# A change to a kernel

A Trainium2 kernel in Tile for eight cores. Each change is traced through the code before it is run; then its result is given, and at the end why.

## The inputs

From the reference program:

~~~python
D_MODEL = 2048
BATCH = 1
SEQ = 256
DEPTH = 1
EPS = 1e-6
SSM_D_INNER = 2 * D_MODEL
SSM_HEAD_DIM = 64
SSM_N_HEADS = SSM_D_INNER // SSM_HEAD_DIM
SSM_N_GROUPS = 8
SSM_HEADS_PER_GROUP = SSM_N_HEADS // SSM_N_GROUPS
SSM_D_STATE = 128
SSM_CONV = 4
SSM_CHUNK = 128
SSM_CONV_DIM = SSM_D_INNER + 2 * SSM_N_GROUPS * SSM_D_STATE
SSM_PROJ = SSM_D_INNER + SSM_CONV_DIM + SSM_N_HEADS
GDN_N_HEADS = 16
GDN_HEAD_K = 128
GDN_HEAD_V = 256
GDN_KEY_DIM = GDN_N_HEADS * GDN_HEAD_K
GDN_VAL_DIM = GDN_N_HEADS * GDN_HEAD_V
GDN_CONV = 4
GDN_CHUNK = 64
GDN_CONV_DIM = 2 * GDN_KEY_DIM + GDN_VAL_DIM
GDN_PROJ = GDN_CONV_DIM + GDN_VAL_DIM + 2 * GDN_N_HEADS
N_BRANCHES = 2
GATE_PROJ = N_BRANCHES * D_MODEL
IN_PROJ = SSM_PROJ + GDN_PROJ + GATE_PROJ
PEER_HEADS = 8
PEER_N_KEYS = 128
PEER_N_EXPERTS = PEER_N_KEYS * PEER_N_KEYS
PEER_D_KEY = 256
PEER_HALF = PEER_D_KEY // 2
PEER_TOPK = 16
PEER_TOKEN_BLOCK = 128
kernel_name = "hybrid_ssd_gdn_peer_block"
~~~

The reference program's inputs, by name, type and shape, before any split over the cores:

~~~text
x: bfloat16 [1, 256, 2048]
mix_norm_w: bfloat16 [1, 2048]
w_in: bfloat16 [1, 2048, 26720]
gate_b: bfloat16 [1, 2, 2048]
ssm_conv_w: bfloat16 [1, 4, 6144]
ssm_conv_b: bfloat16 [1, 6144]
ssm_dt_bias: bfloat16 [1, 64]
ssm_a_log: bfloat16 [1, 64]
ssm_d: bfloat16 [1, 64]
ssm_norm_w: bfloat16 [1, 4096]
gdn_conv_w: bfloat16 [1, 4, 8192]
gdn_dt_bias: bfloat16 [1, 16]
gdn_a_log: bfloat16 [1, 16]
gdn_norm_w: bfloat16 [1, 256]
w_branch_ssm: bfloat16 [1, 4096, 2048]
w_branch_gdn: bfloat16 [1, 4096, 2048]
w_out: bfloat16 [1, 2048, 2048]
ffn_norm_w: bfloat16 [1, 2048]
peer_w_q: bfloat16 [1, 2048, 2048]
peer_sub_keys: bfloat16 [1, 8, 2, 128, 128]
peer_u: bfloat16 [1, 16384, 2048]
peer_v: bfloat16 [1, 16384, 2048]
final_norm_w: bfloat16 [2048]
~~~

## The kernel

This version passes the check below. Parts that the changes do not touch are left out, as marked.

~~~python
from concourse import mybir
import concourse.bass as bass
from concourse.masks import make_identity
from concourse.kernels.custom_comms.mesh import (
    tile_mesh_allgather_device,
    tile_mesh_alltoall_device,
)
ACT = mybir.ActivationFunctionType
ALU = mybir.AluOpType
AX = mybir.AxisListType
F32 = mybir.dt.float32
BF16 = mybir.dt.bfloat16
I32 = mybir.dt.int32
U32 = mybir.dt.uint32
GRP = [list(range(8))]
EPS = 1e-6
GB = 10304
def input_shard_spec():
    c8 = ("core_a", "core_b", "hbm")
    return {
        "w_branch_ssm": (None, None, c8),
        "w_branch_gdn": (None, None, c8),
# ... lines 23 to 35 left out
DBG = None
def kernel(tc, ins, outs):
    nc = tc.nc
    V, S, G, T, SY = nc.vector, nc.scalar, nc.gpsimd, nc.tensor, nc.sync
# ... lines 40 to 42 left out
    def dump(name, ap, shape, dt=F32):
        if DBG is not None:
            d = nc.dram_tensor("dbg_" + name, list(shape), dt)
            G.dma_start(out=d[tuple(slice(None) for _ in shape)], in_=ap)
            DBG.append("dbg_" + name)
    from contextlib import ExitStack
    with ExitStack() as es:
        cst = es.enter_context(tc.tile_pool(name="cst", bufs=1))
        wp = es.enter_context(tc.tile_pool(name="wp", bufs=1))
        ur = es.enter_context(tc.tile_pool(name="ur", bufs=2))
        mid_es = ExitStack()
        mid = mid_es.enter_context(tc.tile_pool(name="mid", bufs=1))
        wk = mid_es.enter_context(tc.tile_pool(name="wk", bufs=2))
        ps = es.enter_context(tc.psum_pool(name="ps", bufs=3))
        ps2 = es.enter_context(tc.psum_pool(name="ps2", bufs=2))
        def rsq1(x, src, scale):
            S.activation(x, src, ACT.Sqrt, bias=epst[0:x.shape[0]], scale=scale)
            V.reciprocal(x, x)
        def acc():
            return ps.tile([128, 512], F32, name="acc", tag="acc")
        def ch():
            return ps.tile([128, 512], F32, name="ch", tag="ch")
        def tpb(dt=BF16):
            return ps2.tile([128, 8, 128], dt, name="tpb", tag="tpb")
        def W16(name, slot):
            return wp.tile([128, 8192], BF16, name=name, tag=f"s{slot}")
        ET = mybir.EngineType
# ... lines 70 to 74 left out
        for tt in range(2):
            for hf in range(2):
                SY.dma_start(out=xs[:, tt, hf * 1024:hf * 1024 + 1024], in_=xv[:, tt, hf * 1024:hf * 1024 + 1024])
        warm = wk.tile([128, 512], BF16, name="warm", tag="warm", bufs=1)
        V.memset(warm[:], 0.0)
# ... lines 80 to 82 left out
        epst = cst.tile([128, 1], F32, name="epst")
        V.memset(epst[:], EPS)
        S.preload_act_table(ACT.Sqrt)
        cw = ur.tile([5, 2048], BF16, name="cw", tag="u")
# ... lines 87 to 90 left out
        itm = ur.tile([128, 1024], I32, name="itm", tag="u")
        iv = itm[:].rearrange("p (a b) -> p a b", a=8)
        mwr = iv[0:16, 6, 0:64].bitcast(BF16)
        S.dma_start(out=mwr, in_=ins["mix_norm_w"][0].rearrange("(a b) -> a b", a=16))
        S.dma_start(out=cw[0:4, 0:512].rearrange("p (a c) -> p a c", a=2),
                    in_=gcw[:, 0:4096].rearrange("p (a c) -> p a c", a=2)[:, :, bass.ds(pid * 256, 256)])
        S.dma_start(out=cw[0:4, 512:1024], in_=gcw[:, bass.ds(pid * 512 + 4096, 512)])
        S.dma_start(out=cw[0:4, 1024:1536], in_=scw[:, bass.ds(pid * 512, 512)])
        S.dma_start(out=cw[0:4, 1536:1792].rearrange("p (a c) -> p a c", a=2),
                    in_=scw[:, 4096:6144].rearrange("p (a c) -> p a c", a=2)[:, :, bass.ds(pid * 128, 128)])
        win = ins["w_in"][0].rearrange("(ko p) n -> p ko n", p=128)
        def load_w(cols, t):
            n = sum(w for _, _, w in cols)
            tv = t[:, 0:16 * n].rearrange("p (ko n) -> p ko n", ko=16)
            o = 0
            for base, mul, w in cols:
                for kh in range(2):
                    SY.dma_start(out=tv[:, kh * 8:kh * 8 + 8, o:o + w],
                                 in_=win[:, kh * 8:kh * 8 + 8, bass.ds(pid * mul + base, w)])
                o += w
            return tv
        w_qk = load_w([(GB, 256, 256), (GB + 2048, 256, 256)], W16("w_qk", 0))
        w_x = load_w([(4096, 512, 256), (4096 + 256, 512, 256)], W16("w_x", 2))
        wsm = cst.tile([128, 16, 12], BF16, name="wsm")
# ... lines 115 to 117 left out
        sb12 = cst.tile([128, 12], BF16, name="sb12")
        V.memset(sb12[:], 0.0)
        al10 = cst.tile([128, 10], BF16, name="al10")
# ... lines 121 to 126 left out
        gnw = cst.tile([128, 256], BF16, name="gnw")
# ... lines 128 to 133 left out
        dsk = cst.tile([128, 8], BF16, name="dsk")
        SY.dma_start(out=dsk[:], in_=ins["ssm_d"][0].partition_broadcast(128))
        snw = cst.tile([128, 512], BF16, name="snw")
# ... lines 137 to 139 left out
        ident = cst.tile([128, 128], BF16, name="ident")
        make_identity(nc, ident[:])
        onesf = cst.tile([128, 128], F32, name="onesf")
        V.memset(onesf[:], 1.0)
        maskU = cst.tile([128, 128], BF16, name="maskU")
# ... lines 145 to 151 left out
        tri = cst.tile([128, 128], F32, name="tri")
        G.affine_select(tri[:], onesf[:], pattern=[[1, 128]], compare_op=ALU.is_ge, fill=0.0, base=0, channel_multiplier=-1)
        G.affine_select(maskU[:], maskU[:], pattern=[[1, 128]], compare_op=ALU.is_ge, fill=-30000.0, base=0, channel_multiplier=-1)
        pT = mid.tile([128, 14, 260], BF16, name="pT")
        G.memset(pT[:, :, 0:3], 0.0)
        Mk = mid.tile([128, 7, 128], BF16, name="Mk")
        mixT = cst.tile([128, 16], F32, name="mixT")
        pt = tpb()
# ... lines 160 to 162 left out
        ss = cst.tile([128, 2], F32, name="ss")
        rsB = cst.tile([128, 256], F32, name="rsB")
        cwT = cst.tile([128, 14, 5], F32, name="cwT")
        for tt in range(2):
            for hf in range(2):
                pt = ps.tile([128, 8, 128], BF16, name="xt", tag="acc") if tt else tpb()
                for k in range(8):
                    ko = hf * 8 + k
                    T.transpose(pt[:, k, :], xs[:, tt, ko * 128:(ko + 1) * 128], ident[:])
                if tt or not hf:
                    V.tensor_tensor(xnT[:, hf * 8:hf * 8 + 8, tt * 128:(tt + 1) * 128], pt[:],
                                    mixT[:, hf * 8:hf * 8 + 8].unsqueeze(2).to_broadcast([128, 8, 128]), ALU.mult)
                else:
                    S.activation(xn[:, 0, :], xs[:, 0, :], ACT.Square, accum_out=ss[:, 0:1])
                    for k in range(8):
# ... lines 178 to 182 left out
        dgs = wk.tile([128, 2, 128], F32, name="dgs", tag="dgs", bufs=1)
        for tt in range(2):
            V.tensor_scalar(dgs[:, tt, :], ident[:], ss[:, tt:tt + 1], None, ALU.mult)
        free = {}
        live = {}
        evt = {}
        NB = {"acc": 3, "ch": 3, "tpb": 2, "sc": 4, "wz": 4, "yo": 1, "rr": 1}
        HOP = 0.2
        scr = [None]
        SCR = {"y1": 0, "yo": 2048, "wz": 3072, "y": 5120, "jk": 6144, "xdt": 7168}
        table = [None]
        def al(tag, shape=None, dt=None, bufs=2):
            NB.setdefault(tag, bufs)
            if tag == "acc":
                t = acc()
            elif tag == "ch":
                t = ch()
            elif tag == "tpb":
                t = tpb()
            elif tag in SCR:
                o = SCR[tag] + len(live.get(tag, [])) % bufs * (1024 if dt == F32 else 512)
                t = scr[0][:, o:o + (1024 if dt == F32 else 512)]
                if dt == F32:
                    t = t.bitcast(F32)
                if len(shape) == 3:
                    t = t.rearrange("p (a b) -> p a b", a=shape[1])
            else:
                t = wk.tile(shape, dt, name=tag, tag=tag, bufs=bufs)
            live.setdefault(tag, []).append([True, id(t), t])
            return t
        def fr(*ts):
            for t in ts:
                for l in live.values():
                    for e in l:
                        if e[2] is t:
                            e[0] = False
        def can(tag):
            l = live.get(tag, [])
            nb = NB.get(tag, 2)
            return len(l) < nb or not l[-nb][0]
        class Thr:
            pass
        thr = []
        def spawn(g, at=0.0, pr=1):
            t = Thr()
            t.g, t.ready, t.pr, t.req, t.eng = g, at, pr, None, None
            adv(t)
        def adv(t):
            try:
                t.req = next(t.g)
                if t not in thr:
                    thr.append(t)
            except StopIteration:
                if t in thr:
                    thr.remove(t)
        def st(*eng, a=(), w=(), bg=False, at=0.0):
            return (eng, a, w, bg, at)
        now = [0.0]
        def run():
            while thr:
                best = None
                for t in thr:
                    eng, a, w, bg, at = t.req
                    if any(x not in evt for x in w) or any(not can(x) for x in a):
                        continue
                    s = max([t.ready, at] + [evt[x] + HOP for x in w])
                    if eng:
                        s = max(s, t.ready + (HOP if t.eng != eng[0][0] else 0.0 if t.eng == "PE" else 0.06))
                        s = max(s, free.get(eng[0][0], 0.0))
                        if t.pr and len(eng[0]) > 2 and table[0] != eng[0][2]:
                            s += 1.3
                    key = (s + 0.06 * t.pr, t.pr)
                    if best is None or key < best[0]:
                        best = (key, t, s)
                if best is None:
                    raise RuntimeError("stuck: %s" % [(t.g.__name__, t.req[1], [x for x in t.req[2] if x not in evt]) for t in thr])
                _, t, s = best
                eng, a, w, bg, at = t.req
                now[0] = s
                for e in eng:
                    d = e[1]
                    if len(e) > 2 and table[0] != e[2]:
                        table[0] = e[2]
                        d += 1.28
# ... lines 267 to 269 left out
                if not bg:
                    t.ready = s
                    t.eng = eng[-1][0] if eng else None
                now[0] = s
                adv(t)
        def done(name):
            evt[name] = now[0]
        qk = mid.tile([128, 2, 512], BF16, name="qk")
        vv = mid.tile([128, 2, 512], BF16, name="vv")
        xx = mid.tile([128, 2, 512], BF16, name="xx")
        Bn = mid.tile([128, 128], BF16, name="Bn")
        BT = mid.tile([128, 256], BF16, name="BT")
        CT = mid.tile([128, 256], BF16, name="CT")
        cvt = W16("cvt", 7)
        UT = [None] * 4
        co = {g: cvt[:, n * 1024:n * 1024 + 1024].rearrange("p (a b) -> p a b", a=4) for n, g in enumerate((0, 8, 4))}
        def cslot(n):
            return cvt[:, 3072 + n * 512:3584 + n * 512].bitcast(F32)
        def tile_thr(j, a):
            yield st(("DVE", .34))
            V.tensor_tensor(pT[:, j, 3:259], a[:, 0:256], rsB[:], ALU.mult)
            fr(a)
            dst = BT[:] if j == 12 else CT[:] if j == 13 else co[j // 4 * 4][:, j % 4, :]
            def tap(k):
                return pT[:, j, k:k + 256]
            ca = cslot({12: 8, 13: 9}.get(j, j if j < 4 else j - 2))
            if j >= 8 and j < 12:
                yield st(("DVE", .33))
                V.tensor_scalar(ca, tap(0), cwT[:, j, 0:1], cwT[:, j, 4:5], ALU.mult, ALU.add)
            else:
                yield st(("ACT", .42))
                S.activation(ca, tap(0), ACT.Identity, bias=cwT[:, j, 4:5], scale=cwT[:, j, 0:1])
# ... lines 302 to 307 left out
        def tile_pool(j, a):
# ... lines 309 to 334 left out
        def group_thr(j0):
            for tt in range(2):
# ... lines 337 to 340 left out
                if j0 == 4:
                    yield st(("ACT", .7))
                    for h in range(2):
                        S.mul(vv[:, tt, h * 256:(h + 1) * 256].rearrange("p (a b) -> p a b", a=2), pt[:, h * 2:h * 2 + 2, :], beta[:, tt, h:h + 1])
                else:
                    yield st(("DVE", .34))
                    V.tensor_copy((qk if j0 == 0 else xx)[:, tt, :].rearrange("p (a b) -> p a b", a=4), pt[:, 0:4, :])
                fr(pt)
                done(f"g{j0}{tt}")
        def bn_thr():
            yield st(("PE", .07), a=("tpb",), w=("c12",))
            pt = al("tpb")
            T.transpose(pt[:, 0, :], BT[:, 0:128], ident[:])
            yield st(("DVE", .14))
            V.tensor_copy(Bn[:], pt[:, 0, :])
            fr(pt)
            done("Bn")
        negA = cst.tile([128, 10], F32, name="negA")
        sm = cst.tile([128, 2, 12], F32, name="sm")
        sp = cst.tile([128, 2, 10], F32, name="sp")
        beta = cst.tile([128, 2, 2], F32, name="beta")
        dta = cst.tile([128, 2, 10], F32, name="dta")
        dt3 = wk.tile([128, 3, 32], F32, name="dt3", bufs=1)
        cs = cst.tile([128, 2, 20], F32, name="cs")
        ncs = cst.tile([128, 2, 10], F32, name="ncs")
        rs3 = wk.tile([96, 128], BF16, name="rs3", bufs=1)
        rsr = wk.tile([96, 2, 128], F32, name="rsr", bufs=1)
        rsm = wk.tile([96, 128], BF16, name="rsm", bufs=1)
        ecs = cst.tile([128, 2, 10], F32, name="ecs")
        tend = cst.tile([128, 2, 10], F32, name="tend")
        sel3 = cst.tile([96, 32], BF16, name="sel3")
        dec = mid.tile([128, 2, 10, 128], BF16, name="dec")
        def small_thr():
# ... lines 374 to 412 left out
            for tt, h0, n in ((0, 8, 2), (1, 8, 2), (0, 0, 4), (0, 4, 4), (1, 0, 4), (1, 4, 4)):
                yield st(("PE", .14 * n), a=("ch",))
                R = al("ch")
# ... lines 416 to 425 left out
        def mk_thr():
            yield st(("DVE", .2))
            V.tensor_tensor(xr, ii, jj, ALU.bitwise_xor)
            for k in range(7):
                yield st(("DVE", .45))
                sh = iv[:, 3 + k % 3, :]
                V.tensor_scalar(sh, xr, k, None, ALU.logical_shift_right)
                V.tensor_scalar(Mk[:, k, :], sh, 1, None, ALU.is_equal)
            done("mk")
        gb = cst.tile([128, 2, 2], F32, name="gb")
        skT = cst.tile([128, 2, 128], F32, name="skT")
# ... lines 437 to 449 left out
        LT = mid.tile([128, 4, 128], BF16, name="LT")
        AT = mid.tile([128, 4, 128], BF16, name="AT")
        kdec = mid.tile([128, 2, 128], BF16, name="kdec")
        gq = mid.tile([128, 2, 2, 128], BF16, name="gq")
        rqk = cst.tile([128, 2, 4], F32, name="rqk")
        rkb = cst.tile([128, 2, 2], F32, name="rkb")
        rkbg = cst.tile([128, 2, 2], F32, name="rkbg")
        rqg = cst.tile([128, 2, 2], F32, name="rqg")
        rke = cst.tile([128, 2, 2], F32, name="rke")
        XTs = [None, None]
        def rsq_steps(x, shape):
            a = wk.tile(list(shape), F32, name="rq_a", tag="rqa", bufs=8)
            b = wk.tile(list(shape), F32, name="rq_b", tag="rqb", bufs=8)
            ai = a[:].bitcast(I32)
            V.tensor_scalar(ai, x.bitcast(I32), 1, None, ALU.logical_shift_right)
            V.tensor_scalar(ai, ai, -1.0, float(0x5F3759DF), ALU.mult, ALU.add)
            for it in range(2):
                V.scalar_tensor_tensor(b[:], a[:], -0.5, a[:], ALU.mult, ALU.mult)
                V.tensor_tensor(b[:], b[:], x, ALU.mult)
                V.scalar_tensor_tensor(x if it == 1 else a[:], b[:], 1.5, a[:], ALU.add, ALU.mult)
        def gdn_thr(tt):
            yield st(("ACT", 1.2), w=(f"g0{tt}",), a=("jk",))
# ... lines 472 to 481 left out
            if tt == 0:
                V.tensor_tensor(rke[:, tt, :], rqk[:, tt, 2:4], tend[:, tt, 8:10], ALU.mult)
            else:
                V.tensor_tensor(rkbg[:, tt, :], rkb[:, tt, :], ecs[:, tt, 8:10], ALU.mult)
                V.tensor_tensor(rqg[:, tt, :], rqk[:, tt, 0:2], ecs[:, tt, 8:10], ALU.mult)
            nt = 3 if tt == 0 else 5
            for h in range(2):
                q_ = qk[:, tt, h * 128:(h + 1) * 128]
# ... lines 490 to 495 left out
                if tt == 0:
                    yield st(("ACT", .2), bg=True)
                    S.mul(kdec[:, h, :], k_, rke[:, tt, h:h + 1])
                else:
                    yield st(("ACT", .4))
                    S.mul(nn[:, 3, :], k_, rkbg[:, tt, h:h + 1])
# ... lines 502 to 510 left out
                if tt == 1:
                    yield st(("ACT", .3), bg=True)
                    S.copy(gq[:, h, :, :], pt[:, 3:5, :])
                fr(pt)
                yield st(("PE", .13), a=("ch",), w=(f"d{tt}8",))
# ... lines 516 to 523 left out
            def mkck(k):
                ck = al(f"ck{tt}", [128, 2, 128], BF16, 2)
                V.tensor_tensor(ck[:], L2, Mk[:, k, :].unsqueeze(1).to_broadcast([128, 2, 128]), ALU.mult)
                return ck
            yield st(("DVE", .4), a=(f"ck{tt}",), w=("mk",))
            ck = mkck(0)
            XT = al(f"XT{tt}", [128, 2, 128], BF16, 2)
            X = al(f"X{tt}", [128, 2, 128], BF16, 2)
# ... lines 532 to 541 left out
            for k in range(1, 7):
# ... lines 543 to 565 left out
                if k < 6:
# ... lines 567 to 569 left out
                    X = Xn
# ... lines 571 to 574 left out
                XT = XTn
# ... lines 576 to 578 left out
        h0t = mid.tile([128, 512], BF16, name="h0")
        ysum = [None, None]
        def ssd_thr(tt):
# ... lines 582 to 592 left out
            cb = al("cb", [128, 128], BF16, 2)
            S.copy(cb[:], pcb[:, 0:128])
            fr(pcb)
            scs = []
            for q in range(2):
                yield st(("DVE", .34), a=("sc",), w=(f"d{tt}{q * 4}",))
                sc = al("sc", [128, 4, 128], BF16, 4)
                V.tensor_tensor(sc[:], dec[:, tt, q * 4:q * 4 + 4, :], cb[:].unsqueeze(1).to_broadcast([128, 4, 128]), ALU.mult)
                scs.append(sc)
            fr(cb)
            yield st(("PE", .27), a=("ch",))
# ... lines 604 to 610 left out
            if tt == 0:
                yield st(("DVE", .6), a=("sc",))
                xde = al("sc", [128, 4, 128], BF16, 4)
                xdev = xde[:].rearrange("p a b -> p (a b)").rearrange("p (a b) -> p a b", a=8)
                V.tensor_tensor(xdev, xdt[:], tend[:, 0, 0:8].unsqueeze(2).to_broadcast([128, 8, 64]), ALU.mult)
# ... lines 616 to 620 left out
                yield st(("ACT", .48))
                S.copy(h0t[:], p_h[:])
                fr(p_h)
                done("h0")
            else:
                fr(xdt)
                yield st(("PE", .27), a=("ch",), w=("h0",))
# ... lines 628 to 638 left out
        vn = mid.tile([128, 2, 512], BF16, name="vn")
        S1 = mid.tile([128, 2, 256], BF16, name="S1")
        osum = pT[:].rearrange("p a b -> p (a b)")[:, 0:2048].bitcast(F32).rearrange("p (a b) -> p a b", a=2)
        def scan_thr():
            for tt in range(2):
# ... lines 644 to 661 left out
                if tt == 0:
# ... lines 663 to 666 left out
                    yield st(("ACT", .48))
                    S.copy(S1[:], p_s[:].rearrange("p (a b) -> p a b", a=2))
                    fr(p_s)
                    done("S1")
                spawn(out_thr(tt), now[0])
        def out_thr(tt):
# ... lines 673 to 681 left out
            oss = wk.tile([128, 2], F32, name="oss", bufs=6)
# ... lines 683 to 693 left out
        yT = cst.tile([128, 2, 2, 4, 128], BF16, name="yT")
        yb = {}
        def z_thr(br, tt, a):
# ... lines 697 to 700 left out
            if br == 0:
# ... lines 702 to 706 left out
                oss = wk.tile([128, 2], F32, name="oss", bufs=6)
# ... lines 708 to 714 left out
                V.scalar_tensor_tensor(y[:], y1[:], oss[:, 0:1], snw[:], ALU.mult, ALU.mult)
            else:
                yield st(("DVE", .6), w=(f"og{tt}",), a=("y",))
                y = al("y", [128, 512], BF16, 2)
# ... lines 719 to 733 left out
        gT = cst.tile([128, 2, 2, 256], BF16, name="gT")
        def gate_thr(g, ct, a):
            yield st(("DVE", .34), w=("gb",))
            V.tensor_tensor(a[:, 0:256], a[:, 0:256], rsB[:], ALU.mult)
            yield st(("ACT", .36, "exp"))
            S.activation(gT[:, g, ct, :], a[:, 0:256], ACT.Tanh, bias=gb[:, g, ct:ct + 1], scale=0.5)
            fr(a)
            if ct == 1:
                yield st(("DVE", .2))
                V.tensor_scalar(gT[:, g, :, :], gT[:, g, :, :], 0.5, 0.5, ALU.mult, ALU.add)
        def main_thr():
            def proj(w, wo, j, at):
                yield st(("PE", .264), a=("acc",), at=at)
                a = al("acc")
                for c in range(8):
                    if c:
                        yield st(("PE", .264))
                    for ko in range(c * 2, c * 2 + 2):
                        T.matmul(a[:, 0:256], w[:, ko, wo:wo + 128], xnT[:, ko, :], start=ko == 0, stop=ko == 15)
                return a
            for i in range(4):
                a = yield from proj(w_qk, i * 128, i, 0)
# ... lines 756 to 765 left out
            for i in range(4):
                a = yield from proj(w_x, i * 128, 8 + i, TX[i // 2])
                spawn((tile_thr if i < 2 else tile_pool)(8 + i, a), now[0])
# ... lines 769 to 771 left out
            for i in range(4):
                a = yield from proj(w_v, i * 128, 4 + i, TV)
                spawn(tile_pool(4 + i, a), now[0])
            for q in range(2):
                UT[q] = W16(f"UT{q}", 2 - q)[:].rearrange("p (k e) -> p k e", k=16)
                SY.dma_start_transpose(out=UT[q], in_=ins["peer_u"][0, q * 512:(q + 1) * 512])
            w_gt = load_w([(22624, 256, 256), (24672, 256, 256)], W16("w_gt", 6))
            for br, w, at in ((0, w_zs, TZS), (1, w_zg, TZG)):
                for tt in range(2):
                    yield st(("PE", .264), a=("acc",), at=at)
                    a = al("acc")
                    for c in range(16):
                        if c:
# ... lines 785 to 797 left out
        pt = tpb()
# ... lines 799 to 803 left out
        TX = (26.5, 29.7)
        TSM = 30.0
        TBC = (35.6, 38.6)
        TV = 45.5
        TZS = 52.3
        TZG = 58.7
        TGT = 65.0
# ... lines 811 to 823 left out
        for tt in range(2):
            spawn(gdn_thr(tt), 0, 0)
        for tt in range(2):
            spawn(ssd_thr(tt), 0, 1)
        spawn(scan_thr(), 0, 0)
        run()
        if DBG is not None:
            print({k: round(v, 1) for k, v in evt.items()})
        yall = [yb[br][:].rearrange("p (u r c t) -> p u r c t", u=2, r=8, c=4) for br in range(2)]
        uv = ins["peer_u"][0].rearrange("(i p) d -> i p d", p=128)
        urow = {}
        def stage_ur(i):
            t = ur.tile([128, 2048], BF16, name="u", tag="u")
            SY.dma_start(out=t[:], in_=uv[i])
            urow[i] = t[:]
        ust = []
        def stage(i, gate):
            if not ust:
                ust.append(W16("ust", 6)[:].rearrange("p (a d) -> p a d", a=4))
            urow[i] = ust[0][:, i - 10, :]
            S.copy(urow[i][0:1, 0:1], gate)
            SY.dma_start(out=urow[i], in_=uv[i])
        def load_b(nm, slot):
            tv = W16(nm, slot)[:].rearrange("p (k n) -> p k n", k=32)
            src = ins[nm][0].rearrange("(k p) n -> p k n", p=128)
            for q in range(2):
                SY.dma_start(out=tv[:, q * 16:q * 16 + 16, :], in_=src[:, q * 16:q * 16 + 16, :])
            return tv
        stage_ur(8)
        stage_ur(9)
        wbs = load_b("w_branch_ssm", 7)
        wbg = load_b("w_branch_gdn", 0)
        xres = cst.tile([128, 512], BF16, name="xres")
        wff = cst.tile([64, 512], BF16, name="wff")
        xw = ins["x"][0].rearrange("(u r t) d -> u r t d", u=2, r=8)
        for b in range(4):
            cols = slice(b * 512, (b + 1) * 512)
            for u in range(2):
                SY.dma_start(out=xres[b * 32 + u * 16:b * 32 + u * 16 + 16, :], in_=ins["x"][0][bass.ds(pid * 16 + u * 128, 16), cols])
            SY.dma_start(out=wff[b * 16:(b + 1) * 16, :], in_=ins["ffn_norm_w"][0, cols].partition_broadcast(16))
        itmp = wk.tile([128, 128], I32, name="itmp", bufs=1)
        iob = cst.tile([128, 128], BF16, name="iob")
        G.iota(itmp[:], pattern=[[1, 128]], base=0, channel_multiplier=0)
        V.tensor_copy(iob[:], itmp[:])
        iof16 = cst.tile([128, 16], F32, name="iof16")
        V.tensor_copy(iof16[:], itmp[:, 0:16])
        selz = cst.tile([128, 240], BF16, name="selz")
        V.memset(selz[:], 0.0)
        with nc.allow_low_precision(reason="0/1 sums"):
            V.tensor_reduce(selz[:, 112:128], ident[:].rearrange("p (r c) -> p c r", r=8), AX.X, ALU.add)
            tm16 = wk.tile([64, 16], F32, name="tm16", bufs=1)
            V.tensor_reduce(tm16[:], ident[0:64, 0:64].rearrange("p (r c) -> p c r", r=4), AX.X, ALU.add)
        m64 = cst.tile([64, 64], F32, name="m64")
        V.tensor_scalar(m64[:].rearrange("p (r c) -> p r c", r=4), tm16[:].unsqueeze(1).to_broadcast([64, 4, 16]), 1.0 / 2048, None, ALU.mult)
        selu = cst.tile([128, 2, 64], BF16, name="selu")
        for u in range(2):
            V.tensor_copy(selu[:, u, :].rearrange("p (b t) -> p b t", b=4), ident[:].rearrange("p (b u t) -> p u b t", b=4, u=2)[:, u])
        mid_es.close()
        l8 = es.enter_context(tc.tile_pool(name="l8", bufs=1, reuse_waits="tile"))
        wk = es.enter_context(tc.tile_pool(name="wk2", bufs=2, reuse_waits="tile"))
        def A8(name, slot, shape, dt=BF16):
            return l8.tile(shape, dt, name=name, tag=f"l{slot}")
        S.preload_act_table(ACT.Sqrt)
        wo = A8("wo", 2, [128, 2, 2048])
        SY.dma_start(out=wo[:], in_=ins["w_out"][0].rearrange("(c p) n -> p c n", p=128))
        wq = A8("wq", 3, [128, 16, 256])
        def load_wq(gate):
            S.copy(wq[0:1, 0, 0:1], gate)
            SY.dma_start(out=wq[:], in_=ins["peer_w_q"][0].rearrange("(k p) n -> p k n", p=128))
        ev = [0]
        def evac(o, i):
            ev[0] += 1
            if ev[0] % 2:
                V.tensor_copy(o, i)
            else:
                S.copy(o, i)
        UTSLOT = (2, 1, 4, 3)
        un = [0]
        def utr(i, hfs=(0, 1)):
            q = i // 4
            if UT[q] is None:
                UT[q] = W16(f"UT{q}", UTSLOT[q])[:].rearrange("p (k e) -> p k e", k=16)
            for hf in hfs:
                pt = ps.tile([128, 8, 128], BF16, name="ut", tag="acc")
                for k in range(8):
                    ko = hf * 8 + k
                    T.transpose(pt[:, k, :], urow[i][:, ko * 128:(ko + 1) * 128], ident[:])
                un[0] += 1
                (S.copy if un[0] % 5 in (2, 4) else V.tensor_copy)(UT[q][:, hf * 8:hf * 8 + 8, (i % 4) * 128:(i % 4 + 1) * 128], pt[:])
        tm = wk.tile([128, 2, 256], F32, name="tm", tag="t2k", bufs=2)
        for ct in range(2):
            a = ch()
            for k in range(32):
                T.matmul(a[:, 0:256].rearrange("p (u t) -> p u t", u=2), wbs[:, k, ct * 128:(ct + 1) * 128],
                         yall[0][:, :, k // 4, k % 4, :], start=k == 0, stop=k == 31)
            V.tensor_tensor(tm[:, ct, :], a[:, 0:256], gT[:, 0, ct, :], ALU.mult)
        mix = wk.tile([128, 2, 256], BF16, name="mix", tag="r1", bufs=1)
        pw = A8("pw", 0, [128, 2, 2048])
        red2 = A8("red2", 1, [128, 2, 2048])
        def bgdn(tt, ct):
            sl = slice(tt * 128, (tt + 1) * 128)
            a = ch()
            for k in range(32):
                T.matmul(a[:, 0:128], wbg[:, k, ct * 128:(ct + 1) * 128], yall[1][:, tt, k // 4, k % 4, :], start=k == 0, stop=k == 31)
            t = wk.tile([128, 128], F32, name="tms", tag="t1k", bufs=4)
            V.tensor_tensor(t[:], a[:, 0:128], gT[:, 1, ct, sl], ALU.mult)
            V.tensor_tensor(mix[:, ct, sl], t[:], tm[:, ct, sl], ALU.add)
        def wout(tt):
            sl = slice(tt * 128, (tt + 1) * 128)
            for b in range(4):
                a = ch()
                for ct in range(2):
                    T.matmul(a[:], mix[:, ct, sl], wo[:, ct, b * 512:(b + 1) * 512], start=ct == 0, stop=ct == 1)
                evac(pw[:, tt, b * 512:(b + 1) * 512], a[:])
            tile_mesh_alltoall_device(tc, red2[:, tt, :], pw[:, tt, :], "R (S t) d -> S (R t) d", replica_groups=GRP)
        red2v = [None, None]
        ph = [None, None]
        def hpre(u):
            ph[u] = ch()
            T.matmul(ph[u][0:64, :], selu[:, u, :], xres[:], start=True, stop=False)
        def hsel(u):
            for b in range(4):
                T.matmul(ph[u][0:64, :], selz[:, 112 - b * 16:176 - b * 16], red2[:, u, b * 512:(b + 1) * 512], start=False, stop=b == 3)
        def tok_rs(s, m):
            p_ = ch()
            T.matmul(p_[0:m.shape[0], 0:1], m, s[:], start=True, stop=True)
            rsq1(s[:], p_[0:m.shape[0], 0:1], 1.0)
        hss = {}
        hhl = {}
        hnT = A8("hnT", 2, [128, 2, 8, 256])
        hv = [hnT[:, u].rearrange("p r (j b t) -> p r j b t", j=4, b=4) for u in range(2)]
        def hsq(u):
            hss[u] = wk.tile([64, 1], F32, name="hss")
            hjk = wk.tile([64, 512], BF16, name="hjk", tag="jk1", bufs=1)
            S.activation(hjk[:], ph[u][0:64, :], ACT.Square, accum_out=hss[u][:])
        hnr = {}
        def hrs(u):
            tok_rs(hss[u], m64[:])
            hnr[u] = wk.tile([64, 512], BF16, name="hnr", tag="r1", bufs=1)
            V.scalar_tensor_tensor(hnr[u][:], ph[u][0:64, :], hss[u][:], wff[:], ALU.mult, ALU.mult)
        def hgat(u):
            hnl = wk.tile([128, 256], BF16, name="hnl")
            pt = tpb()
            for j in range(4):
                T.transpose(pt[:, j, 0:64], hnr[u][:, j * 128:(j + 1) * 128], ident[0:64, 0:64])
            V.tensor_copy(hnl[:].rearrange("p (a b) -> p a b", a=4), pt[:, 0:4, 0:64])
            tile_mesh_allgather_device(tc, hnT[:, u], hnl[:], "R p f -> S p R f", replica_groups=GRP)
            hhl[u] = wk.tile([64, 2, 512], BF16, name="hhl")
            S.copy(hhl[u][:, 0, :], ph[u][0:64, :])
            V.tensor_tensor(hhl[u][:, 1, :], ph[u][0:64, :], hhl[u][:, 0, :], ALU.subtract)
        def hn(u, ko):
            return hv[u][:, :, ko % 4, ko // 4, :]
        def v3(a):
            return a.rearrange("p (r t) -> p r t", r=8)
        qT = wk.tile([128, 2, 256], F32, name="qT", tag="t2k", bufs=2)
        def qmm(u):
            a = ch()
            for p in range(2):
                for ko in range(16):
                    T.matmul(v3(a[:, p * 128:(p + 1) * 128]), wq[:, ko, p * 128:(p + 1) * 128], hn(u, ko), start=ko == 0, stop=ko == 15)
            S.copy(qT[:, :, u * 128:(u + 1) * 128], a[:, 0:256].rearrange("p (a b) -> p a b", a=2))
        bgdn(0, 0)
        bgdn(0, 1)
        utr(8)
        wout(0)
        r0 = red2[0:1, 0, 0:1]
        bgdn(1, 0)
        hpre(0)
        bgdn(1, 1)
        hsel(0)
        hsq(0)
        load_wq(r0)
        stage(10, r0)
        wout(1)
        hrs(0)
        hgat(0)
        utr(9)
        hpre(1)
        utr(10)
        h0 = hnT[0:1, 0, 7, 255:256]
        for i in (11, 12, 13):
            stage(i, h0)
        qmm(0)
        gall = A8("gall", 3, [128, 2, 128, 16])
        gin = A8("gin", 1, [128, 2, 8, 256])
        coef = A8("coef", 0, [128, 16, 256])
        def umm(n):
            u, i = n // 8, n % 8 * 2
            a = acc()
            for h in range(2):
                for ko in range(16):
                    T.matmul(v3(a[:, h * 128:(h + 1) * 128]), UT[i // 4][:, ko, (i % 4 + h) * 128:(i % 4 + h + 1) * 128], hn(u, ko), start=ko == 0, stop=ko == 15)
            S.activation(coef[:, i:i + 2, u * 128:(u + 1) * 128], a[:, 0:256].rearrange("p (a b) -> p a b", a=2), ACT.Gelu)
        vt = []
        vsrc = ins["peer_v"][0].rearrange("(i p) d -> p i d", p=128)
        VSLOT = (7, 0, 5, 6)
        def vload(p, gate=None):
            q, h = divmod(p, 2)
            if h == 0:
                vt.append(W16(f"V{q}", VSLOT[q])[:].rearrange("p (i d) -> p i d", i=4))
            tv = vt[q]
            if gate is not None:
                S.copy(tv[0:1, h * 2, 0:1], gate)
            SY.dma_start(out=tv[:, h * 2:h * 2 + 2, :], in_=vsrc[:, q * 4 + h * 2:q * 4 + h * 2 + 2, :])
        def scores(tt):
            psc = ch()
            for p in range(2):
                T.matmul(psc[:, p * 128:(p + 1) * 128], qT[:, p, tt * 128:(tt + 1) * 128], skT[:, p, :], start=True, stop=True)
            sc = wk.tile([128, 2, 128], F32, name="sc2", tag="t1k", bufs=4)
            S.copy(sc[:], psc[:, 0:256].rearrange("p (a b) -> p a b", a=2))
            return sc
        def top16(vals, v, ix, n):
            V.max(v[:, 0:8], vals)
            V.max_index(ix[:, 0:8], v[:, 0:8], vals)
            c2 = wk.tile([128, 256], F32, name="c2", tag="t1k", bufs=4)
            V.match_replace(c2[:, 0:n], v[:, 0:8], vals, -3e38)
            V.max(v[:, 8:16], c2[:, 0:n])
            V.max_index(ix[:, 8:16], v[:, 8:16], c2[:, 0:n])
        def routeA(tt, sc):
            v16 = wk.tile([128, 2, 16], F32, name="v16")
            i16 = wk.tile([128, 2, 16], U32, name="i16")
            for p in range(2):
                top16(sc[:, p, :], v16[:, p, :], i16[:, p, :], 128)
            i16f = wk.tile([128, 2, 16], F32, name="i16f")
            V.tensor_copy(i16f[:], i16[:])
            cand = wk.tile([128, 16, 16], F32, name="cand", tag="t1k", bufs=4)
            V.tensor_tensor(cand[:], v16[:, 0, :].unsqueeze(2).to_broadcast([128, 16, 16]),
                            v16[:, 1, :].unsqueeze(1).to_broadcast([128, 16, 16]), ALU.add)
            tv_ = wk.tile([128, 16], F32, name="tv")
            ti_ = wk.tile([128, 16], U32, name="ti")
            top16(cand[:].rearrange("p a b -> p (a b)"), tv_[:], ti_[:], 256)
            return v16, i16f, tv_, ti_
        def routeB(v16, i16f, tv_, ti_):
            info = wk.tile([128, 3, 16], BF16, name="info")
            gx = wk.tile([128, 16], F32, name="gx")
            gs = wk.tile([128, 1], F32, name="gs")
            V.tensor_scalar(gs[:], tv_[:, 0:1], -1.0, None, ALU.mult)
            S.activation(gx[:], tv_[:], ACT.Exp, bias=gs[:])
            ab = wk.tile([128, 2, 16], U32, name="ab")
            V.tensor_scalar(ab[:, 0, :], ti_[:], 4, None, ALU.logical_shift_right)
            V.tensor_scalar(ab[:, 1, :], ti_[:], 15, None, ALU.bitwise_and)
            abf = wk.tile([128, 2, 16], F32, name="abf")
            V.tensor_copy(abf[:], ab[:])
            for w in range(2):
                oh = wk.tile([128, 16, 16], F32, name="oh", tag="t1k", bufs=4)
                V.tensor_tensor(oh[:], abf[:, w, :].unsqueeze(2).to_broadcast([128, 16, 16]),
                                iof16[:].unsqueeze(1).to_broadcast([128, 16, 16]), ALU.is_equal)
                V.tensor_tensor(oh[:], oh[:], i16f[:, w, :].unsqueeze(1).to_broadcast([128, 16, 16]), ALU.mult)
                with nc.allow_low_precision(reason="indices up to 127 are exact in bf16"):
                    V.tensor_reduce(info[:, w, :], oh[:], AX.X, ALU.add)
            gs2 = wk.tile([128, 1], F32, name="gs2")
            V.tensor_reduce(gs2[:], gx[:], AX.X, ALU.add)
            V.reciprocal(gs2[:], gs2[:])
            V.tensor_scalar(info[:, 2, :], gx[:], gs2[:], None, ALU.mult)
            return info
        slots = {}
        def send_info(tt, info):
            pt = tpb()
            for w in range(3):
                T.transpose(pt[0:16, w, :], info[:, w, :], ident[:])
            i48 = wk.tile([16, 3, 128], BF16, name="i48")
            S.copy(i48[:], pt[0:16, 0:3, :])
            slot = wk.tile([128, 3, 16], BF16, name="slot")
            tile_mesh_alltoall_device(tc, slot[:], i48[:], "R k v (S t) -> S (R k) v t", replica_groups=GRP)
            slots[tt] = slot
        def slf_of(tt):
            slf = wk.tile([128, 3, 16], F32, name="slf")
            S.copy(slf[:], slots[tt][:])
            return slf
        def gates(tt, slf, t4):
            pg = ch()
            for t in range(4):
                tk = t4 * 4 + t
                A_ = wk.tile([128, 128], BF16, name="A_", bufs=8)
                B_ = wk.tile([128, 128], BF16, name="B_", bufs=8)
                V.tensor_scalar(A_[:], iob[:], slf[:, 0, tk:tk + 1], slf[:, 2, tk:tk + 1], ALU.is_equal, ALU.mult)
                V.tensor_scalar(B_[:], iob[:], slf[:, 1, tk:tk + 1], None, ALU.is_equal)
                T.matmul(pg[:, t * 128:(t + 1) * 128], B_[:], A_[:], start=True, stop=True)
            S.copy(gall[:, tt, :, t4 * 4:t4 * 4 + 4].rearrange("p i t -> p t i"), pg[:].rearrange("p (t i) -> p t i", t=4))
        def send_gates(tt):
            tile_mesh_alltoall_device(tc, gin[:, tt], gall[:, tt].rearrange("p (s i) t -> p s (i t)", s=8), "R p S f -> S p R f", replica_groups=GRP)
        def gate_coef(tt, i):
            c3 = coef[:, i, tt * 128:(tt + 1) * 128].rearrange("p (r t) -> p r t", r=8)
            V.tensor_tensor(c3, c3, gin[:, tt].rearrange("p r (i t) -> p r i t", i=16)[:, :, i, :], ALU.mult)
        sc0 = scores(0)
        def vg(p, i):
            vload(p, coef[0:1, i % 8 * 2, i // 8 * 128:i // 8 * 128 + 1])
        ra0 = routeA(0, sc0)
        hsel(1)
        hsq(1)
        umm(0)
        hrs(1)
        umm(1)
        hgat(1)
        stage_ur(14)
        stage_ur(15)
        vload(0, coef[0:1, 2, 0:1])
        info0 = routeB(*ra0)
        utr(11)
        umm(2)
        utr(12)
        umm(3)
        qmm(1)
        sc1 = scores(1)
        ra1 = routeA(1, sc1)
        vg(1, 3)
        utr(13)
        umm(4)
        utr(14)
        send_info(0, info0)
        vg(2, 4)
        utr(15)
        umm(5)
        slf0 = slf_of(0)
        vg(3, 5)
        umm(6)
        vg(4, 6)
        info1 = routeB(*ra1)
        umm(7)
        vg(5, 7)
        umm(8)
        send_info(1, info1)
        gates(0, slf0, 0)
        umm(9)
        gates(0, slf0, 1)
        slf1 = slf_of(1)
        umm(10)
        gates(0, slf0, 2)
        umm(11)
        gates(0, slf0, 3)
        send_gates(0)
        fwB = ur.tile([64, 512], BF16, name="fwB", tag="u")
        for b in range(4):
            SY.dma_start(out=fwB[b * 16:(b + 1) * 16, :], in_=ins["final_norm_w"][b * 512:(b + 1) * 512].partition_broadcast(16))
        umm(12)
        vg(6, 12)
        gates(1, slf1, 0)
        umm(13)
        gates(1, slf1, 1)
        umm(14)
        vg(7, 14)
        gates(1, slf1, 2)
        umm(15)
        gates(1, slf1, 3)
        send_gates(1)
        for i in range(16):
            gate_coef(0, i)
        S.preload_act_table(ACT.Sqrt)
        part = W16("part", 2)[:, 0:4096].rearrange("p (a b) -> p a b", a=2)
        red = A8("red", 2, [128, 2, 2048])
        def vmm(tt, b):
            a = acc()
            for i in range(16):
                T.matmul(a[:], coef[:, i, tt * 128:(tt + 1) * 128], vt[i // 4][:, i % 4, b * 512:(b + 1) * 512], start=i == 0, stop=i == 15)
            evac(part[:, tt, b * 512:(b + 1) * 512], a[:])
        def vsend(tt, b0, n):
            sl = slice(b0 * 512, (b0 + n) * 512)
            tile_mesh_alltoall_device(tc, red[:, tt, sl], part[:, tt, sl], "R (S t) d -> S (R t) d", replica_groups=GRP)
        ov = out[0].rearrange("(u r t) (b w c) -> u b w t r c", u=2, r=8, b=4, w=2)
        pf = [None, None]
        def vres(u):
            pf[u] = ch()
            for k in range(2):
                T.matmul(pf[u][0:64, :], ident[0:64, 0:64], hhl[u][:, k, :], start=k == 0, stop=False)
        def vsel(u, b, stop=False):
            T.matmul(pf[u][0:64, :], selz[:, 112 - b * 16:176 - b * 16], red[:, u, b * 512:(b + 1) * 512], start=False, stop=stop)
        fss = {}
        def fnorm1(u):
            fss[u] = wk.tile([64, 1], F32, name="fss")
            fjk = wk.tile([64, 512], BF16, name="fjk", tag="jk1", bufs=1)
            S.activation(fjk[:], pf[u][0:64, :], ACT.Square, accum_out=fss[u][:])
        def fnorm2(u):
            tok_rs(fss[u], m64[:])
            fo = wk.tile([64, 512], BF16, name="fo", tag="r1", bufs=1)
            fall = A8(f"fall{u}", (3, 1)[u], [64, 2, 8, 256])
            for w in range(2):
                cs_ = slice(w * 256, (w + 1) * 256)
                V.scalar_tensor_tensor(fo[:, cs_], pf[u][0:64, cs_], fss[u][:], fwB[:, cs_], ALU.mult, ALU.mult)
                tile_mesh_allgather_device(tc, fall[:, w], fo[:, cs_], "R p f -> S p R f", replica_groups=GRP, stream=f"out{w}")
                for b in range(4):
                    (SY if b % 2 or u == 0 else S).dma_start(out=ov[u, b, w], in_=fall[b * 16:b * 16 + 16, w, :, :])
        vmm(0, 0)
        vmm(0, 1)
# ... lines 1207 to 1232 left out
~~~

## The check

Each version is built for the chip and then run in the instruction-level simulator with its race detector on. The run must end, and the outputs must be finite and agree with the reference within bounds. A version can fail by a data race, a semaphore race, a deadlock, NaN or inf, wrong values, a read of memory that it has not written, or a refusal by the build. The simulator fills memory that was never written with NaN and refuses most reads of bytes that still belong to an earlier tile. Tile gives a tile its slot at its first write; tiles of one tag take their slots in the order in which the code first writes them, while other ready work may be reordered; a deadlock over slots is found when the kernel is built. The race detector takes semaphore waits and drains, with what follows from them, as order. Queue order serves between TensorE's matmuls and transposes, except in the row-tile case below; on another engine it does not order a compute instruction's write after an earlier compute instruction's read, whatever the distance. It also counts as data races, when nothing orders them, two engines on one PSUM bank and 32-partition quadrant, reads included; two matmuls from different row tiles of one tiling mode into one bank and quadrant; and two Pool instructions in which different Q7 cores both read or both write the same 16 partitions, the cores being counted from each operand's start partition. A wait on an engine's compute instruction covers its earlier compute instructions. Most reads of SBUF or PSUM bytes last written under another tensor's name are refused, padding included.

## Change 1, to the kernel above

~~~diff
--- before.py
+++ after.py
@@ -899,7 +899,7 @@
                 S.copy(o, i)
         UTSLOT = (2, 1, 4, 3)
         un = [0]
-        def utr(i, hfs=(0, 1)):
+        def utr(i, hfs=(0, 1), e=None):
             q = i // 4
             if UT[q] is None:
                 UT[q] = W16(f"UT{q}", UTSLOT[q])[:].rearrange("p (k e) -> p k e", k=16)
@@ -909,7 +909,7 @@
                     ko = hf * 8 + k
                     T.transpose(pt[:, k, :], urow[i][:, ko * 128:(ko + 1) * 128], ident[:])
                 un[0] += 1
-                (S.copy if un[0] % 5 in (2, 4) else V.tensor_copy)(UT[q][:, hf * 8:hf * 8 + 8, (i % 4) * 128:(i % 4 + 1) * 128], pt[:])
+                (S.copy if e == 'A' or e is None and un[0] % 5 in (2, 4) else V.tensor_copy)(UT[q][:, hf * 8:hf * 8 + 8, (i % 4) * 128:(i % 4 + 1) * 128], pt[:])
         tm = wk.tile([128, 2, 256], F32, name="tm", tag="t2k", bufs=2)
         for ct in range(2):
             a = ch()
@@ -928,13 +928,14 @@
             t = wk.tile([128, 128], F32, name="tms", tag="t1k", bufs=4)
             V.tensor_tensor(t[:], a[:, 0:128], gT[:, 1, ct, sl], ALU.mult)
             V.tensor_tensor(mix[:, ct, sl], t[:], tm[:, ct, sl], ALU.add)
-        def wout(tt):
+        def wout(tt, bs=range(4)):
             sl = slice(tt * 128, (tt + 1) * 128)
-            for b in range(4):
+            for b in bs:
                 a = ch()
                 for ct in range(2):
                     T.matmul(a[:], mix[:, ct, sl], wo[:, ct, b * 512:(b + 1) * 512], start=ct == 0, stop=ct == 1)
                 evac(pw[:, tt, b * 512:(b + 1) * 512], a[:])
+        def a2a(tt):
             tile_mesh_alltoall_device(tc, red2[:, tt, :], pw[:, tt, :], "R (S t) d -> S (R t) d", replica_groups=GRP)
         red2v = [None, None]
         ph = [None, None]
@@ -959,7 +960,7 @@
         hnr = {}
         def hrs(u):
             tok_rs(hss[u], m64[:])
-            hnr[u] = wk.tile([64, 512], BF16, name="hnr", tag="r1", bufs=1)
+            hnr[u] = wk.tile([64, 512], BF16, name="hnr", tag="jk1", bufs=1)
             V.scalar_tensor_tensor(hnr[u][:], ph[u][0:64, :], hss[u][:], wff[:], ALU.mult, ALU.mult)
         def hgat(u):
             hnl = wk.tile([128, 256], BF16, name="hnl")
@@ -984,21 +985,25 @@
             S.copy(qT[:, :, u * 128:(u + 1) * 128], a[:, 0:256].rearrange("p (a b) -> p a b", a=2))
         bgdn(0, 0)
         bgdn(0, 1)
-        utr(8)
+        hpre(0)
         wout(0)
+        a2a(0)
         r0 = red2[0:1, 0, 0:1]
         bgdn(1, 0)
-        hpre(0)
         bgdn(1, 1)
         hsel(0)
-        hsq(0)
         load_wq(r0)
         stage(10, r0)
-        wout(1)
+        hsq(0)
+        wout(1, (0, 1))
         hrs(0)
+        hpre(1)
+        wout(1, (2, 3))
+        utr(8, (0,), "D")
         hgat(0)
+        a2a(1)
+        utr(8, (1,), "A")
         utr(9)
-        hpre(1)
         utr(10)
         h0 = hnT[0:1, 0, 7, 255:256]
         for i in (11, 12, 13):
@@ -1007,13 +1012,17 @@
         gall = A8("gall", 3, [128, 2, 128, 16])
         gin = A8("gin", 1, [128, 2, 8, 256])
         coef = A8("coef", 0, [128, 16, 256])
-        def umm(n):
+        ua = {}
+        def umm(n, hs=(0, 1)):
             u, i = n // 8, n % 8 * 2
-            a = acc()
-            for h in range(2):
+            if 0 in hs:
+                ua[n] = acc()
+            a = ua[n]
+            for h in hs:
                 for ko in range(16):
                     T.matmul(v3(a[:, h * 128:(h + 1) * 128]), UT[i // 4][:, ko, (i % 4 + h) * 128:(i % 4 + h + 1) * 128], hn(u, ko), start=ko == 0, stop=ko == 15)
-            S.activation(coef[:, i:i + 2, u * 128:(u + 1) * 128], a[:, 0:256].rearrange("p (a b) -> p a b", a=2), ACT.Gelu)
+            if 1 in hs:
+                S.activation(coef[:, i:i + 2, u * 128:(u + 1) * 128], a[:, 0:256].rearrange("p (a b) -> p a b", a=2), ACT.Gelu)
         vt = []
         vsrc = ins["peer_v"][0].rearrange("(i p) d -> p i d", p=128)
         VSLOT = (7, 0, 5, 6)
@@ -1039,11 +1048,14 @@
             V.match_replace(c2[:, 0:n], v[:, 0:8], vals, -3e38)
             V.max(v[:, 8:16], c2[:, 0:n])
             V.max_index(ix[:, 8:16], v[:, 8:16], c2[:, 0:n])
-        def routeA(tt, sc):
-            v16 = wk.tile([128, 2, 16], F32, name="v16")
-            i16 = wk.tile([128, 2, 16], U32, name="i16")
-            for p in range(2):
+        def routeA1(tt, sc, ps_, v16=None, i16=None):
+            if v16 is None:
+                v16 = wk.tile([128, 2, 16], F32, name="v16")
+                i16 = wk.tile([128, 2, 16], U32, name="i16")
+            for p in ps_:
                 top16(sc[:, p, :], v16[:, p, :], i16[:, p, :], 128)
+            return v16, i16
+        def routeA2(v16, i16):
             i16f = wk.tile([128, 2, 16], F32, name="i16f")
             V.tensor_copy(i16f[:], i16[:])
             cand = wk.tile([128, 16, 16], F32, name="cand", tag="t1k", bufs=4)
@@ -1105,37 +1117,41 @@
         def gate_coef(tt, i):
             c3 = coef[:, i, tt * 128:(tt + 1) * 128].rearrange("p (r t) -> p r t", r=8)
             V.tensor_tensor(c3, c3, gin[:, tt].rearrange("p r (i t) -> p r i t", i=16)[:, :, i, :], ALU.mult)
+        umm(0)
         sc0 = scores(0)
         def vg(p, i):
             vload(p, coef[0:1, i % 8 * 2, i // 8 * 128:i // 8 * 128 + 1])
-        ra0 = routeA(0, sc0)
         hsel(1)
         hsq(1)
-        umm(0)
+        ra0 = routeA1(0, sc0, (0,))
+        umm(1, (0,))
         hrs(1)
-        umm(1)
+        umm(1, (1,))
+        umm(2, (0,))
         hgat(1)
+        ra0 = routeA2(*routeA1(0, sc0, (1,), *ra0))
         stage_ur(14)
         stage_ur(15)
         vload(0, coef[0:1, 2, 0:1])
         info0 = routeB(*ra0)
-        utr(11)
-        umm(2)
-        utr(12)
+        umm(2, (1,))
+        utr(11, (0, 1), "A")
         umm(3)
         qmm(1)
+        utr(12, (0,), "A")
         sc1 = scores(1)
-        ra1 = routeA(1, sc1)
+        ra1 = routeA2(*routeA1(1, sc1, (0, 1)))
         vg(1, 3)
-        utr(13)
+        utr(12, (1,), "A")
         umm(4)
-        utr(14)
         send_info(0, info0)
+        utr(13, (0, 1), "A")
         vg(2, 4)
-        utr(15)
+        utr(14, (0, 1), "A")
         umm(5)
         slf0 = slf_of(0)
         vg(3, 5)
+        utr(15, (0, 1), "A")
         umm(6)
         vg(4, 6)
         info1 = routeB(*ra1)
~~~

### Trace

1. The diff, in order.
 - `utr` gains `e`: it chooses which engine copies PSUM (tag acc) to `UT[q]`.
 - `wout` gains `bs`, and its all-to-all moves into `a2a(tt)` (`pw`, `red2`).
 - `hnr` moves from tag r1 to tag jk1 (both bufs=1).
 - First call block: `hpre(0)` goes before `wout(0)`; `wout(1)` is cut in two around `hrs(0)` and `hpre(1)`; `utr(8)` moves late and is cut by `hf`; `a2a(1)` follows `hgat(0)`.
 - `umm` gains `hs`, and its PSUM tile lives in `ua[n]`.
 - `routeA` becomes `routeA1` and `routeA2`.
 - Second call block: `umm(0)` precedes `scores(0)`, `umm(1)` and `umm(2)` are cut, and `utr(11)` to `utr(15)` are reordered with `e="A"`.

2. `e`. `e == 'A' or e is None and un[0] % 5 in (2, 4)` groups as 'A', or (None and the modulus); "D" gives `V.tensor_copy`. The source is a bf16 PSUM tile of 8×128×2 = 2048 bytes, one bank; the destination is SBUF. The Trainium skill gives both ScalarE and VectorE a PSUM read of any dtype, so both forms are legal.

3. Tag ch, three slots. Can the earlier `hpre(0)` starve `wout(0)`? First writes are: bgdn(0,0), bgdn(0,1), ph0, then four tiles of `wout(0)`, two of `bgdn(1, ·)`, two of `wout(1, (0, 1))`, the `tok_rs` tile, ph1, two of `wout(1, (2, 3))`. ph0 is held from `hpre(0)` to the `hhl` copies in `hgat(0)`. Under strict rotation, b=2 of `wout(0)` would fall on ph0's slot and hang, because `hsel(0)` needs `a2a(0)`, which follows b=3.

4. Is rotation the rule? Slots come from a free pool. The old order also settles it: ph0, bgdn(1,1), b0 and then b1 of `wout(1)` would have met ph0's slot while its release needed the later `tok_rs` tile. So ph0 keeps one slot and two circulate, each freed by `evac` or by the multiply in `bgdn`.

5. The tightest place is after `hpre(1)`: ph0 and ph1 hold two slots. The `tok_rs` tile is freed by `S.activation(x, src, ACT.Sqrt, ...)`, whose inputs come from `hsq(0)`, already issued. Tile b=2 takes that slot, `evac` frees it, b=3 takes it again. `hgat(0)` then frees ph0. Later `qmm(0)`, `scores(0)` and `tok_rs` of `hrs(1)` run in two slots beside ph1. No cycle.

6. Open accumulation. ph0 is opened with `start=True, stop=False`, and `wout(0)` starts other groups before `hsel(0)`. Would their starts clear ph0's bits? A start clears only its own 2 KiB bank, and every ch tile is [128, 512] F32, a full bank. ph0 and ph1 keep separate banks; closed.

7. Tag jk1. Order of first writes: hjk(0) in `hsq(0)`, hnr(0) in `hrs(0)`, hjk(1) in `hsq(1)`, hnr(1) in `hrs(1)`, later `fjk`. hjk(0) has no reader after its activation. hnr(0) is last read by the transposes of `hgat(0)`, which the code places before `hsq(1)`; hnr(1) by `hgat(1)`. Each slot reuse waits for an earlier release. Both shapes are [64, 512] BF16, so no growth.
 Had hnr stayed in r1, it would have waited for `mix`, still read by `wout(1, (2, 3))` after `hrs(0)`; the new tag removes that wait. The next r1 tile printed is `fo`, far later.

8. l8 slots. l2: `wo` is last read by `wout(1, (2, 3))`, which precedes `hgat(0)`, the first writer of `hnT`. l0: `pw` is last read by `a2a(1)`, and `coef` is first written by the activation of `umm(0)`, after it in code. l1: `red2` is last read by `hsel(1)`, long before `send_gates(0)` writes `gin`. l3: `wq` is last read by `qmm(1)`, before `gates(0, slf0, 0)`. All four orders hold.

9. Collectives. The order was a2a 0, a2a 1, gather 0, gather 1; it becomes a2a 0, gather 0, a2a 1, gather 1, alike on all eight cores. Does gather 0 need a2a 1? `hgat(0)` needs `hnr[0]`, made from ph0 and `hss[0]`, which need `red2[:, 0]` only. `hsel(1)` reads `red2[:, 1]` after `a2a(1)`, and `a2a(1)` follows all four `evac` writes of `pw[:, 1]`. No circular wait in the printed calls; the helper's interior is not printed, and nothing is concluded from it.

10. Split `umm`. `umm(2, (0,))` sets `ua[2] = acc()` and fills columns 0:128; `umm(2, (1,))` fills 128:256 in the same tile and runs the activation. The second `start` clears the bits of the whole bank, but columns 0:128 are complete and only bits are cleared, not data. Between the halves of `umm(1)` and of `umm(2)` no other acc tile is taken, so one of three slots is open. `umm(1, (1,))` comes before `vload(0, coef[0:1, 2, 0:1])`, so row 2 is written.

11. UT columns. `umm(4)` needs rows 8 and 9: both halves of `utr(8)` and `utr(9)` come first. `umm(5)` needs 10, 11; `umm(6)` 12, 13; `umm(7)` 14, 15. `utr(11)` is before `umm(3)`, both halves of `utr(12)` before `umm(4)`, 13 and 14 before `umm(5)`, 15 before `umm(6)`. All are written before use. Gates: `vg(1, 3)` reads row 6 after `umm(3)`, `vg(2, 4)` row 8 after `umm(4)`, `vg(3, 5)` row 10 after `umm(5)`.

12. Staging. `stage_ur(14)` takes the slot of row 8 (tag u, two slots). `utr(8)` is now later, yet both halves still come before `stage_ur(14)`, and `utr(9)` before `stage_ur(15)`. `fwB` follows `utr(14)`.

13. Routing. `ra0` is first `(v16, i16)`; `routeA1(0, sc0, (1,), *ra0)` fills p=1 of the same tiles; `routeA2` unpacks two values and ends in the old return of four, which `routeB(*ra0)` takes. Its body uses neither `tt` nor `sc`. In tag t1k, four slots, sc0 lives longer, with only c2 tiles between its two uses; c2 for p=1, `cand` and the last c2 then fit. No stall.

14. Forecast. No fault is found. The riskiest new access is ph0 held in ch across all of `wout(0)`; `evac(pw[:, tt, b * 512:(b + 1) * 512], a[:])` frees the other slots and closes it. The remaining doubt lies in the exchanged order of gather 0 and a2a 1, and in lines from 1207 on that are left out. A pass is expected.

Verdict before the run: it passes the check (chance of passing: 85 in 100).

### Result

The version passed the check.

## Why change 1 passed

A near version deadlocked:

~~~text
concourse.bass_interp.DeadlockException: Deadlock detected!
Tile hnT_1632 (needed by I-1857, InstRemoteDMABroadcastHostgenTriggerAnt from custom_comms/mesh.py::135) is waiting for a slot of tag 'l2' of pool 'l8' (bufs=1); all of that tag's slots are held by wo_1557.
Tile hnr_1826 (needed by I-1827, InstTensorScalarPtr from kernel.py::964) is waiting for a slot of tag 'r1' of pool 'wk2' (bufs=1); all of that tag's slots are held by mix_1629.
Tile ch_1834 (needed by I-1835, InstMatmult from kernel.py::936) is waiting for a slot of tag 'ch' (without tag= or offset=, a tile's tag is its name) of pool 'ps' (bufs=3); all of that tag's slots are held by ch_1706, ch_1828, ch_1830.
[cut]
~~~

From that version to this one:

~~~diff
--- before.py
+++ after.py
@@ -961,5 +961,5 @@
         def hrs(u):
             tok_rs(hss[u], m64[:])
-            hnr[u] = wk.tile([64, 512], BF16, name="hnr", tag="r1", bufs=1)
+            hnr[u] = wk.tile([64, 512], BF16, name="hnr", tag="jk1", bufs=1)
             V.scalar_tensor_tensor(hnr[u][:], ph[u][0:64, :], hss[u][:], wff[:], ALU.mult, ALU.mult)
         def hgat(u):
~~~

The riskiest place is `hrs(0)`, which now stands between `wout(1, (0, 1))` and `wout(1, (2, 3))`. `mix` holds the only slot of tag r1, and b=3 of `wout(1)` still reads it through `T.matmul(a[:], mix[:, ct, sl], ...)`. The line that keeps this right is `hnr[u] = wk.tile([64, 512], BF16, name="hnr", tag="jk1", bufs=1)`: its predecessor in jk1 is hjk(0), which no later instruction reads.

With r1 the message shows the cycle. hnr_1826 waits for mix_1629. ch_1834, needed by a matmul of `wout`, waits while ch_1706, ch_1828 and ch_1830 hold all three ch slots; by code order these are likely ph0, ph1 and the b=2 tile, with ch_1834 as b=3. ph0 cannot be freed before the multiply that writes `hnr` reads it. The b=2 tile's copy is the seventh `evac`, hence `V.tensor_copy`, and likely stands behind that multiply on VectorE. ph1 is held until `hsel(1)`, which reads what `a2a(1)` delivers, and so waits for b=3 itself. b=3 therefore never runs, `mix` stays held, and wo_1557 keeps hnT_1632 waiting.

The deciding rule is in the check's text and the message: a tile gets its slot at first write, after the holder's release. In the kernel before the change r1 was safe because the whole `wout(1)` preceded `hrs(0)`. The near version's deadlock is found at build, so nothing reaches a chip.

The trace in hindsight. The forecast was right. Step 7 decided it: "Had hnr stayed in r1, it would have waited for `mix`, still read by `wout(1, (2, 3))` after `hrs(0)`" is the wait that the near version's message prints. It stopped at the wait and did not follow it round through the ch slots, though step 5 had counted ph0 and ph1 as holding two of three. 

The result settles, for the build and simulator, the two doubts of step 14: gather 0 ahead of a2a 1, and the unprinted lines from 1207 on. Step 4's "Slots come from a free pool" is borne out by the old order it counts.

To carry over. When a call that writes a bufs=1 tile is moved between two halves of a split loop, check whether the second half still reads the tag's current holder, and whether that half needs a PSUM slot that is freed only after the moved call's write, be it by a later reader or by a copy queued behind that write on the same engine.
